# A change to a kernel

A Trainium2 kernel in raw Bass. Each change is traced through the code before it is run; then its result is given, and at the end why.

## The inputs

From the reference program:

~~~python
D_MODEL = 1024
BATCH = 1
SEQ = 256
DEPTH = 1
CHUNK = 64
N_MEM = 256
SB_HEADS = 8
SB_HEAD_DIM = 64
SB_WIDTH = SB_HEADS * SB_HEAD_DIM
SB_BLOCK = 128
CONV_CH = 256
CONV_WIDTH = 31
SSM_CH = 256
SSM_GROUP = 16
SSM_GROUPS = SSM_CH // SSM_GROUP
SSM_STATE = 64
MIX_WIDTH = SB_WIDTH + CONV_CH + SSM_CH
IN_PROJ = 3 * SB_WIDTH + 2 * CONV_CH + SSM_CH
XA_HEADS = 4
XA_HEAD_DIM = D_MODEL // XA_HEADS
XA_WIDTH = XA_HEADS * XA_HEAD_DIM
FFN_HIDDEN = ((int(math.ceil(8 * D_MODEL / 3)) + 255) // 256) * 256
EPS = 1e-6
CTX_LEN = 256
GRID_W = 64
ML_WIDTH = D_MODEL // 2
ML_HEADS = 4
ML_HEAD_DIM = ML_WIDTH // ML_HEADS
ML_CHUNK = 128
GLA_WIDTH = D_MODEL - ML_WIDTH
GLA_HEADS = 4
GLA_DV = GLA_WIDTH // GLA_HEADS
GLA_KEY_WIDTH = GLA_WIDTH // 2
GLA_DK = GLA_KEY_WIDTH // GLA_HEADS
GLA_RANK = 16
GLA_TAU = 16.0
GLA_CHUNK = 64
CONV_W = 3
MIX_WIDTH_2 = ML_WIDTH + GLA_WIDTH
P_TOTAL = sum(PROJ_WIDTHS)
PEER_HEADS = 8
PEER_NKEYS = 128
PEER_TOPK = 16
PEER_QDIM = 256
def setup_inputs(seed=0):
    out = dict(first_inputs(seed))
    for name, value in second_inputs(seed + 1).items():
        if name != "x":
            out[name + "_2"] = value
    return out
def setup_inputs(seed=0):
    import zlib
    import numpy as np
    out = dict(_drawn_inputs(seed))
    spreads = {}
    factors = {'norm_mix_g': 3.025,
     'sb_q_norm_g': 8.0,
     'sb_k_norm_g': 8.0,
     'conv_dw_b': 2.975,
     'conv_ln_g': 5.95,
     'conv_ln_b': 6.282,
     'ssm_lam_re': 8.0,
     'ssm_b_re': 2.695,
     'ssm_c_re': 2.701,
     'branch_norm_g': 3.648,
     'norm_xa_g': 8.0,
     'norm_mem_g': 8.0,
     'xa_q_norm_g': 8.0,
     'xa_k_norm_g': 8.0,
     'norm_ffn_g': 4.634,
     'ctx_2': 2.835,
     'b_mod_2': 4.27,
     'norm1_g_2': 8.0,
     'ml_norm_g_2': 200.0,
     'gla_lr_w2_2': 2.88,
     'gla_alpha_b_2': 21.824,
     'gla_norm_g_2': 41.558,
     'norm2_g_2': 64.0,
     'norm_f_g_2': 24.328,
     'c_ctx_2': 2.979,
     'ml_conv_w_2': 8.0}
    for name, (base, spread) in spreads.items():
        noise = np.random.default_rng([zlib.crc32(name.encode()), seed]).standard_normal(out[name].shape)
        drawn = base * np.exp(spread * noise) if base else spread * noise
        out[name] = jnp.asarray(drawn.astype(out[name].dtype))
    for name, factor in factors.items():
        out[name] = (out[name] * factor).astype(out[name].dtype)
    return out
~~~

## The kernel

This version passes the check below. Parts that the changes do not touch are left out, as marked.

~~~python
from contextlib import ExitStack
import math
import concourse.bass as bass
from concourse import mybir
ALU = mybir.AluOpType
ACT = mybir.ActivationFunctionType
AX = mybir.AxisListType
F32 = mybir.dt.float32
F32R = mybir.dt.float32r
U32 = mybir.dt.uint32
I32 = mybir.dt.int32
P = 128
D = 1024
KD = D // P
T = 256
TB = T // P
EPS = 1e-6
RING, SLOT = 6, 2048
# ... lines 19 to 30 left out
FH = 2816
FB = FH // P
# ... lines 33 to 40 left out
SQUARES_AT = {"mix_sum": 0, "ffn_sum": 4, "lat_sum": 8, "peer_sum": 12}
# ... lines 42 to 55 left out
        self.number, self.bank, self.takers, self.rank = {}, {}, {}, {}
        self.count, self.turn = 0, [0, 0]
        self.takes = {}
        self.in_bank = [None] * 2 * BANKS
    def add(self, key, takers, banked=True, upper=0):
        assert key not in self.number, key
        self.number[key] = self.count
        self.count += 1
        self.takers[key] = takers
        before = None
        if banked:
            b = BANKS * upper + self.turn[upper] % BANKS
            self.turn[upper] += 1
            before, self.in_bank[b] = self.in_bank[b], key
            self.bank[key] = b
        for r in takers:
            self.takes[r] = self.takes.get(r, 0) + 1
            self.rank[key, r] = self.takes[r]
        return before
class Area:
    def __init__(self, ap, size):
        self.ap, self.size, self.at, self.top = ap, size, 0, 0
# ... lines 78 to 92 left out
def program(nc, d):
    plan = Products()
    items, released = [], []
    halves_, halves_released = [], []
    first_items, first_made = [], []
    with ExitStack() as ctx:
# ... lines 99 to 101 left out
        def sem(name):
            return ctx.enter_context(nc.semaphore(name))
        x = sb("x", [P, KD, T])
        par = sb("par", [P, NPAR])
        ones = sb("ones", [P, P])
# ... lines 107 to 123 left out
        split = views("split_", F32R, {**big_parts, **shapes})
        big, ring = whole["big"], whole["ring"]
        places, at = {}, 0
# ... lines 127 to 135 left out
        ps = ctx.enter_context(nc.psum_tensor("ps", [P, 8, 512], F32))
# ... lines 137 to 145 left out
        sq = area.take(KD, T)
        std = area.take(2, 512)
# ... lines 148 to 179 left out
        area.at = first + 0
# ... lines 181 to 183 left out
        area.at = first
# ... lines 185 to 191 left out
        area.at = first
        hid = area.take(FB, T)
        f_both = area.take(2, 2, T)
        assert first == big_parts["head"][1]
        hid_low, hid_high = split["hid_low"], split["hid_high"]
        fh_high, fh_low = (split["ffn_h"][:, i] for i in range(2))
        fw_high, fw_low = (split["ffn_w"][:, i] for i in range(2))
        right = h[:, 0:4, :].rearrange("p (n m) t -> p n m t", m=2)
        area.at = first
# ... lines 201 to 205 left out
        dec = raw.rearrange("p (e d s t) -> p e d s t", e=2, d=2, s=4)
        q_z = raw[:, 0:2048].rearrange("p (j i t) -> p j i t", j=2, i=4)
        att = area.ap[:, first:first + MH * 512].rearrange("p (j d b h t) -> p j d b h t", j=2, d=2, b=2, h=2)
# ... lines 209 to 216 stand in the diff
        la = area.take(4, 512)
        cs = area.take(4, 512)
        gla_sq = la[:, 0:2, :]
# ... lines 220 to 227 left out
        area.at = max(area.at, late + 10 * 512)
# ... lines 229 to 233 left out
        mix2 = area.take(8, T)
        mlh, glh = mix2[:, 0:4], mix2[:, 4:8]
        after_all = area.at
        area.at = late
# ... lines 238 to 242 left out
        area.at = first
# ... lines 244 to 267 left out
        split_slots = split["ring"].rearrange("p s (n w) -> p (s n) w", n=2)
# ... lines 269 to 271 left out
        tokens_place = [t.rearrange("p a k t -> p (a k t)").rearrange("p (n w) -> p n w", n=4) for t in (hh, split["hh"])]
        v_tile, v_low = ([own[:, n, :] for n in range(4, 8)] + [added[:, n, :] for n in range(4)]
                         for own, added in zip((half_slots, split_slots), tokens_place))
        h_high, h_low = split["hh"][:, 0], split["hh"][:, 1]
# ... lines 276 to 278 left out
        memory_high, memory_low = split["hh"][:, 1], split["hh"][:, 0]
        mixed_high, mixed_low = rounded_at(FIRST_HIGH[4]), rounded_at(MIXED)
        query_sq = big[:, QUERY_SQ:QUERY_SQ + KD * T].rearrange("p (k t) -> p k t", k=KD)
# ... lines 282 to 287 stand in the diff
        std_f = idx[:, 0, :]
        h_std = idx[:, 1, :]
        token_sums = half_slots[:, 4:6, :]
        final_sq = half_slots[:, 6:8, :].rearrange("p n w -> p (n w)").rearrange("p (k t) -> p k t", k=KD)
        turned = ps[:, 0:4, :].rearrange("p (b h) (k t) -> p b (h k) t", b=TB, k=4)
        gained = big[:, 0:KD * T].rearrange("p (b k t) -> p b k t", b=TB, k=KD)
        loaded = sem("inputs_loaded")
        in_ring = [sem(f"weights_in_slot{i}") for i in range(RING)]
        made = sem("product_made")
# ... lines 297 to 299 left out
        def flag(name):
            if name not in flags:
                flags[name] = sem(name)
            return flags[name]
# ... lines 304 to 311 left out
        def activation_bank(q):
            return ps[:, plan.bank["psc", 1, q % 2], 0:T]
        def weight_bank(half):
            return ps[:, plan.bank["psc", 1, 2 + half], :]
        def u_before(g):
# ... lines 317 to 324 stand in the diff
            at = first_items[n]
            high = first_high[n % 3 if n < 14 else 3 + (n - 14) % 3]
            return at, ring[:, at % RING, :], high, split["ring"][:, at % RING, :]
# ... lines 328 to 330 left out
        class Steps:
# ... lines 332 to 334 left out
            def link(self, ins):
                self.n += 1
                ins.then_inc(chain[self.name], 1)
# ... lines 338 to 341 left out
            def took(self, key, ins):
                self.taken += 1
                assert plan.rank[key, self.name] == self.taken, key
                ins.then_inc(drained[self.name], 1)
            def after(self, key, taker=None):
                for r in ([taker] if taker else plan.takers[key]):
                    self.eng.wait_ge(drained[r], plan.rank[key, r])
            def wait(self, name, n=1):
                self.eng.wait_ge(flag(name), n)
        def ffn_banks(j):
            return ps[:, 2 * ((j + 1) % 2):2 * ((j + 1) % 2) + 2, :]
        block = ctx.enter_context(nc.Block())
        @block.tensor
        def _(pe):
            open_items = []
            def after(key, taker=None):
                for r in ([taker] if taker else plan.takers[key]):
                    pe.wait_ge(drained[r], plan.rank[key, r])
            def begin(key, *takers, upper=0):
                before = plan.add(key, takers, upper=upper)
                if before is not None:
                    after(before)
                return ps[:, plan.bank[key], :]
            def weights(name, i, width=SLOT):
                n = len(items)
                items.append((name, i, width))
                released.append(None)
                open_items.append(n)
                pe.wait_ge(in_ring[n % RING], landed(n))
                return ring[:, n % RING, 0:width]
# ... lines 372 to 376 left out
            def half_split(n, nk=KD):
                pe.wait_ge(flag("halves_split"), n + 1)
                return (t.rearrange("p (k c) -> p k c", k=nk) for t in half_tiles(n)[1:])
# ... lines 380 to 388 stand in the diff
                        if arriving_ and t == 2:
                            pe.wait_ge(flag(arriving_[1]), k + 1)
                        last = mm(out, w[:, k, :], rhs[:, k, :], first_ and t == 0 and k == 0, t == 2 and k == KD - 1)
                return last
# ... lines 393 to 396 left out
            def mm(out, lhsT, rhs, start=True, stop=True):
                return nc.tensor.matmul(out, lhsT, rhs, start=start, stop=stop, skip_group_check=True)
            def project(key, takers, name, i, rhs, nk=KD, halves=2, n=T, upper=0):
                bank = begin(key, *takers, upper=upper)
                w = weights(name, i, halves * nk * P).rearrange("p (m k c) -> p m k c", m=halves, k=nk)
# ... lines 402 to 406 left out
            def total(key, parts, takers=("act",), n=T, ones_=None, upper=0):
                bank = begin(key, *takers, upper=upper)
                for i, part in enumerate(parts):
                    last = mm(bank[:, 0:n], ones if ones_ is None else ones_, part, i == 0, i == len(parts) - 1)
                last.then_inc(made, 1)
            def tokens(key, takers, w, act, block_, upper=0):
                bank = begin(key, *takers, upper=upper)
# ... lines 414 to 419 stand in the diff
                    after(plan.in_bank[b])
                return ps[:, b, :]
            def part_of_sum(bank, key, i):
                pe.wait_ge(flag("norm_squares"), SQUARES_AT[key] + i + 1)
                for k in (2 * i, 2 * i + 1):
                    last = mm(bank[:, 0:T], ones, sq[:, k, :], k == 0, k == KD - 1)
                return last
            def whole_sum(bank, key, last):
                plan.add(key, ("act",))
                assert ps[:, plan.bank[key], :] == bank
                last.then_inc(made, 1)
# ... lines 431 to 443 left out
            def first_weights(name, i):
# ... lines 445 to 448 left out
                _, _, high, low = first_tiles(n)
# ... lines 450 to 757 left out
                xa_outputs(hd)
            mod_turn(2)
            after(("xo", XH - 1), "act")
# ... lines 761 to 784 stand in the diff
                for b in (2 * ((j + 1) % 2), 2 * ((j + 1) % 2) + 1):
                    if j < 2 and plan.in_bank[b] is not None:
                        after(plan.in_bank[b])
# ... lines 788 to 795 stand in the diff
                    for n, (w, rhs) in enumerate(((high, fh_high), (low, fh_high), (high, fh_low))):
                        if n == 2:
# ... lines 798 to 808 stand in the diff
                            mm(both[:, m, :], high[:, m, k, :], split["ffn_h"][:, :, k, :], k == 0, False)
                        for k in range(KD):
                            last = mm(both[:, m, 0:T], low[:, m, k, :], fh_high[:, k, :], False, k == KD - 1)
                last.then_inc(made, 1)
                release()
                if j == 1:
                    pe.wait_ge(flag("squares_folded"), 1)
                    total("ctx_sum", [sq[:, 0, :]], upper=1)
            after("ctx_sum")
            for j in range(FB // 2):
                weights("ffn_out", j)
                high, low = (w[:, (FB + j) % 3, :].rearrange("p (k c) -> p k c", k=2) for w in (fw_high, fw_low))
                pe.wait_ge(w_split, len(first_items) + FB + j + 1)
                for i in range(2):
                    n = 2 * j + i
                    pe.wait_ge(flag("hid_split"), n + 1)
                    for m in range(KD):
                        c = slice(m * P, (m + 1) * P)
                        last = split_mm(sums[:, m, :], high[:, i, c], low[:, i, c], hid_high[:, n, :], hid_low[:, n, :],
                                        n == 0 and m % 2 == 0, n == FB - 1)
                plan.add(("ffn_out", j), ("dve",) if j == FB // 2 - 1 else (), banked=False)
                last.then_inc(made, 1)
                release()
            sum_bank, gate_bank = ahead_of(0), ahead_of(1)
# ... lines 833 to 845 stand in the diff
            release_half(gates)
            def keys_of(name, n, upper=0):
                for m in range(n):
                    if (name, m) in (("mk", 0), ("mk", 1)):
                        w = first_keys[m]
                        plan.add((name, m), ("act",))
                        bank = ps[:, plan.bank[name, m], :]
                        assert bank == key_banks[m]
                    else:
                        w = next_half("w2_" + name, m // 2, m % 2)
                        bank = begin((name, m), "act", upper=upper)
                        three(bank[:, 0:T], w, ctx_high, ctx_low, True)
                    three(bank[:, T:], w, lat_high, lat_low, False).then_inc(made, 1)
# ... lines 859 to 874 left out
            def values_of(name, b, ws, upper=0):
                bank = begin((name, b), "act", upper=upper)
                high, low = (ctx_high, ctx_low) if b < 2 else (lat_high, lat_low)
# ... lines 878 to 964 left out
            def mix2_sum(i, squares_):
                bank = begin(("mix2_sum", i), "act")
                mm(bank, ones, squares_).then_inc(made, 1)
# ... lines 968 to 1001 left out
            out_banks = []
            for i in range(4):
                b = BANKS + (plan.turn[1] + i) % BANKS
                after(plan.in_bank[b])
# ... lines 1006 to 1050 stand in the diff
                pe.wait_ge(w_split, before_queries + i + 1)
                both = []
                for part in ((0, 1), (2,)):
                    for m in range(2):
                        if part == (0, 1):
                            both.append(begin(("pq", i, m), "act", "dve"))
                        for n in part:
                            if (i, m, n) == (0, 0, 2):
                                pe.wait_ge(flag("query_in_low"), KD + 1)
                            for k in range(KD):
                                if (i, m, n) == (0, 0, 0):
                                    pe.wait_ge(flag("query_in_high"), k + 2)
                                last = mm(both[m][:, 0:T + 2], (high, low, high)[n][:, m, k, :],
# ... lines 1064 to 1199 left out
        def _(sp):
# ... lines 1201 to 1204 left out
            for n, item in enumerate(items):
# ... lines 1206 to 1223 left out
                elif n >= RING:
                    sp.wait_ge(made, released[n - RING])
                sp.dma_start(ring[:, n % RING, 0:width], d[name][i]).then_inc(in_ring[n % RING], 16)
# ... lines 1227 to 1283 left out
        def _(dve):
# ... lines 1285 to 1366 left out
            for i in range(2):
                v.tensor_tensor(trig[:, i], trig[:, i], rot[:, i], ALU.subtract).then_inc(flag("turns_ready"), 1)
# ... lines 1369 to 1374 left out
            def taps(lo, hi):
                for j in range(lo, hi):
                    for a in range(2):
                        src, w = pad[:, a, j:j + T], col("dw_w", 2 * j + a)
                        if j == 0:
                            ins = v.tensor_scalar(conv[:, a, :], src, w, col("dw_b", a), ALU.mult, ALU.add)
                        else:
                            ins = v.scalar_tensor_tensor(conv[:, a, :], src, w, conv[:, a, :], ALU.mult, ALU.add)
                        ins.then_inc(flag("taps_done"), 1)
# ... lines 1384 to 1414 left out
            v.reciprocal(std[:, 0, :], std[:, 0, :]).then_inc(flag("qk_inverse"), 1)
# ... lines 1416 to 1456 left out
            def first_low(*ns):
                for n in ns:
                    _, raw_, high, low = first_tiles(n)
                    s.wait("weights_rounded", n + 1)
                    v.tensor_tensor(low, raw_, high.bitcast(F32), ALU.subtract).then_inc(flag("weights_split"), 1)
# ... lines 1462 to 1467 left out
            v.tensor_tensor(memory_low, other, memory_high.bitcast(F32), ALU.subtract).then_inc(flag("memory_split"), 1)
# ... lines 1469 to 1488 left out
            for key, at, src, n in (("ssm_sum", 0, ys, 2), ("conv_sum", 1, cvo, 2), ("sb_sum", 0, None, 4)):
                r = reciprocal_std(key, T, at)
                first_ = {"ssm_sum": 6, "conv_sum": 4, "sb_sum": 0}[key]
# ... lines 1492 to 1498 left out
            def add_to_x(key, i):
                bank = s.product((key, i))
                two = x[:, 2 * i:2 * i + 2, :].rearrange("p a t -> p (a t)")
                s.took((key, i), v.tensor_tensor(two, two, bank, ALU.add))
            def inverses(name, at):
                s.after(name + "_sum", "act")
                v.reciprocal(std[:, at, 0:T], std[:, at, 0:T]).then_inc(flag(name + "_inverse"), 1)
# ... lines 1506 to 1515 left out
            v.tensor_tensor(mixed_low, mixed, mixed_high.bitcast(F32), ALU.subtract).then_inc(flag("mixed_split"), 1)
# ... lines 1517 to 1525 left out
            for k in range(KD):
                s.wait("h_xa", k + 1)
                v.scalar_tensor_tensor(xq_low[:, k, :], x[:, k, :], col("xa_g", k), xq_high[:, k, :].bitcast(F32),
                                       ALU.mult, ALU.subtract).then_inc(flag("h_xa_low"), 1)
# ... lines 1530 to 1543 left out
            def outputs(hd):
                bank = s.product(("xo", hd))
                s.after(("xo", hd), "act")
                two = slice(2 * hd, 2 * hd + 2)
# ... lines 1548 to 1560 left out
            def ffn_low(n):
                q = n % 3
                s.wait("weights_rounded", len(first_items) + n + 1)
                v.tensor_tensor(fw_low[:, q, :], ring[:, (ffn_at + n) % RING, :], fw_high[:, q, :].bitcast(F32),
                                ALU.subtract).then_inc(flag("weights_split"), 1)
# ... lines 1566 to 1583 left out
            s.wait("ffn_h_high_ready", KD)
            v.tensor_tensor(fh_low, h, fh_high.bitcast(F32), ALU.subtract).then_inc(flag("ffn_h_split"), 1)
# ... lines 1586 to 1602 left out
            for j in range(FB):
                both = f_both[:, j % 2]
                dve.wait_ge(made, number(("ffn", j)))
                left = ffn_banks(j)[:, :, 0:T]
                if j:
# ... lines 1608 to 1610 left out
                    v.tensor_tensor(both, both, both_r, ALU.mult).then_inc(flag("ffn_normed"), 1)
# ... lines 1612 to 1619 left out
                v.tensor_tensor(hid[:, j, :], both[:, 1, :], both[:, 0, :], ALU.mult).then_inc(flag("hid_ready"), 1)
# ... lines 1621 to 1636 left out
            def half_low(*ns):
                for n in ns:
                    raw_, high, low = half_tiles(n)
                    s.wait("halves_high", n + 1)
                    v.tensor_tensor(low, raw_, high.bitcast(F32), ALU.subtract).then_inc(flag("halves_split"), 1)
            s.wait("ctx_high_ready")
            v.tensor_tensor(ctx_low, other, ctx_high.bitcast(F32), ALU.subtract).then_inc(flag("ctx_split"), 1)
            half_low(0)
            dve.wait_ge(made, number(("ffn_out", FB // 2 - 1)))
            for i in range(4):
                two = x[:, 2 * i:2 * i + 2, :]
# ... lines 1648 to 1655 left out
            def lat_remainder(k):
                s.wait("lat_high_ready", k + 1)
                v.scalar_tensor_tensor(lat_low[:, k, :], h[:, k, :], mod[:, 0, k, 0:1], lat_high[:, k, :].bitcast(F32),
                                       ALU.add, ALU.subtract).then_inc(flag("lat_split"), 1)
# ... lines 1660 to 1690 left out
            v.tensor_tensor(gd[:, T:], i_gate[:, T:], f_sum[:, T:], ALU.subtract).then_inc(flag("gate_rows_ready"), 1)
# ... lines 1692 to 1698 left out
            v.tensor_tensor(rows2[:, 0], f_sum[:, T:], m_row, ALU.subtract).then_inc(flag("m_rows_ready"), 1)
# ... lines 1700 to 1839 left out
            for i in range(4):
# ... lines 1841 to 1854 left out
                for n, c in enumerate(order[:3]):
                    last = v.scalar_tensor_tensor(st[:, i, order[n + 1], :], st[:, i, c, :], e_end[:, i, 4 + c:5 + c],
                                                  add(4 + c), ALU.mult, ALU.add)
                    if n == 0:
                        link(last)
# ... lines 1860 to 1876 stand in the diff
                    last = v.scalar_tensor_tensor(mix2[:, c, :], mix2[:, c, :], g_, r[:, j * T:(j + 1) * T], ALU.mult, ALU.mult)
                link(last)
# ... lines 1879 to 1894 stand in the diff
                                ALU.subtract).then_inc(flag("weights_split"), 1)
            query_low(0)
            query_low(1)
            s.wait("query_in_high", 1)
            v.tensor_tensor(query_low_in[:, :, T:], mod[:, 3], query_high_in[:, :, T:].bitcast(F32), ALU.subtract)\
                .then_inc(flag("query_in_low"), 1)
            for i in range(4):
                bank = s.product(("mix2_out", i))
# ... lines 1903 to 1906 left out
                s.took(("mix2_out", i), last)
# ... lines 1908 to 1934 left out
            for k in range(KD):
                s.wait("h_high_ready", k + 1)
                v.scalar_tensor_tensor(h_low[:, k, :], h[:, k, :], mod[:, 3, k, 0:1], h_high[:, k, :].bitcast(F32),
                                       ALU.add, ALU.subtract).then_inc(flag("h_split"), 1)
# ... lines 1939 to 1944 left out
            def low_of(kind, c, q):
                low, tile, high = (u_low[:, q, :], u_tile[:, q, :], u_high[q]) if kind == "u" else \
                    (v_low[q], v_tile[q], v_high[q % 4])
                dve.wait_ge(flag(kind + "_high_ready"), c + 1)
                v.tensor_tensor(low, tile, high.bitcast(F32), ALU.subtract).then_inc(flag(kind + "_split"), 1)
# ... lines 1950 to 2007 left out
            dve.wait_ge(made, emptied(RING - 1))
# ... lines 2009 to 2034 left out
            def low_weighted(c, q):
                dve.wait_ge(flag("w_high_ready"), c + 1)
                v.tensor_tensor(w_low[:, q, :], weighted_[:, q, :], w_high[:, q, :].bitcast(F32), ALU.subtract).then_inc(e_ready, 1)
# ... lines 2038 to 2079 left out
        def _(act):
# ... lines 2081 to 2083 left out
                return a_(dst, src, ACT.Square)
            def std_of(key, count, n=T, at=0, added=eps):
                bank = s.product(key)
                s.took(key, a_(std[:, at, 0:n], bank[:, 0:n], ACT.Sqrt, bias=added[:, :], scale=1.0 / count))
# ... lines 2088 to 2093 stand in the diff
            a_(sm[:, 0, :], cols("log_dt"), ACT.Exp).then_inc(flag("ssm_dt_ready"), 1)
            s.wait("ssm_a_ready")
            a_(sm[:, 4, :], sm[:, 1, :], ACT.Exp)
            def squares_by_pair(key, added, behind=None):
                for i in range(4):
                    added(i)
                    pair = slice(2 * i, 2 * i + 2)
                    squares(sq[:, pair, :], x[:, pair, :]).then_inc(flag("norm_squares"), 1)
# ... lines 2102 to 2105 left out
            std_of("mix_sum", D)
# ... lines 2107 to 2113 left out
            a_(trig[:, 0], trig[:, 1], ACT.Copy, bias=0.25).then_inc(flag("turns_scaled"), 1)
            def mod_row(r):
# ... lines 2116 to 2118 left out
                a_(mod_rows[:, r % 2, :], mod_sum[:, r, :], ACT.Copy).then_inc(flag("mod_rows_ready"), 1)
            s.wait("mem_loaded", 16)
            squares(sq, other).then_inc(flag("squares_ready"), 1)
# ... lines 2122 to 2141 left out
            a_(sm[:, 21, 0:1], sm[:, 0, 0:1], ACT.Copy).then_inc(flag("squares_ready"), 1)
# ... lines 2143 to 2151 left out
            a_(memory_high, other, ACT.Copy).then_inc(flag("memory_split"), 1)
# ... lines 2153 to 2158 left out
            def round_first(*ns):
                for n in ns:
                    at, raw_, high, _ = first_tiles(n)
                    act.wait_ge(in_ring[at % RING], landed(at))
# ... lines 2163 to 2168 left out
                    a_(high, raw_, ACT.Copy).then_inc(flag("weights_rounded"), 1)
            round_first(0)
            def conv_out():
                s.after("pw2", "dve")
                squares(sq[:, 4:6, :], cvo).then_inc(flag("branch_squares_ready"), 1)
# ... lines 2174 to 2197 left out
            squares(sq[:, 6:8, :], ys).then_inc(flag("branch_squares_ready"), 1)
# ... lines 2199 to 2221 left out
            a_(sm[:, 21, 0:1], sm[:, 0, 0:1], ACT.Copy).then_inc(flag("branch_squares_ready"), 1)
# ... lines 2223 to 2226 left out
            squares(sq, xk).then_inc(flag("squares_ready"), 1)
            for n, part in enumerate((slice(6, 8), slice(4, 6), slice(0, 4))):
                s.wait("mixed_ready", n + 1)
                a_(mixed_high[:, part, :], mixed[:, part, :], ACT.Copy).then_inc(flag("mixed_split"), 1)
# ... lines 2231 to 2235 left out
            for i in range(4):
# ... lines 2237 to 2241 left out
                for k in (2 * i, 2 * i + 1):
                    a_(xq_high[:, k, :], x[:, k, :], ACT.Copy, scale=col("xa_g", k)).then_inc(flag("h_xa"), 1)
# ... lines 2244 to 2257 left out
            a_(xs[:, 0, 0:1], eps[:, :], ACT.Copy).then_inc(flag("squares_ready"), 1)
# ... lines 2259 to 2283 left out
            ffn_at = items.index(("ffn_in", 0, SLOT))
            def ffn_high(n):
                at = ffn_at + n
                act.wait_ge(in_ring[at % RING], 16 * (at // RING + 1))
                if n >= 3:
                    act.wait_ge(made, number(("ffn", n - 3) if n - 3 < FB else ("ffn_out", n - 3 - FB)))
                a_(fw_high[:, n % 3, :], ring[:, at % RING, :], ACT.Copy).then_inc(flag("weights_rounded"), 1)
# ... lines 2291 to 2293 left out
                s.after(("xa_out", i), "dve")
            def scaled_high(i):
                pair = slice(2 * i, 2 * i + 2)
# ... lines 2297 to 2303 stand in the diff
                if j == 1:
                    s.wait("ffn_h_split")
                if j >= 3:
                    s.after(("ffn", j - 2), "dve")
                act.wait_ge(made, number(("ffn", j)))
                s.took(("ffn", j), a_(right[:, j % 2], ffn_banks(j)[:, :, T:], ACT.Copy))
            for j in range(FB):
# ... lines 2311 to 2318 left out
                a_(hid_high[:, j, :], hid[:, j, :], ACT.Copy).then_inc(flag("hid_high_ready"), 1)
                if j == 1:
                    std_of("ctx_sum", D, T, 1)
                if j + 1 < FB:
                    copy_right(j + 1)
            for n in range(FB + 3, FB + FB // 2):
                ffn_high(n)
            def half_high(*ns):
                for n in ns:
                    raw_, high, _ = half_tiles(n)
                    act.wait_ge(flag(f"half_in_slot{HALF_SLOTS[n % 5]}"), 16 * (n // 5 + 1))
                    a_(high, raw_, ACT.Copy).then_inc(flag("halves_high"), 1)
            s.wait("other_ready", 2)
            act.wait_ge(made, released[max(n for n in range(items.index(None)) if n % RING == RING - 1)])
            a_(ctx_high, other, ACT.Copy).then_inc(flag("ctx_high_ready"), 1)
            half_high(0, 1)
            squares_by_pair("lat_sum", lambda i: s.wait("x_added", i + 1) if i < 3 else
# ... lines 2336 to 2342 stand in the diff
            half_high(3, 4)
            bank = s.product("gates")
            a_(g_rows[:, 0], bank[0:36, :], ACT.Identity, bias=col("ig_b", 0, 36))
# ... lines 2346 to 2439 left out
            out_gate("mo", 1, ACT.Sigmoid)
            half_high(26, 27, 28)
            out_gate("gr", 0, ACT.Silu)
# ... lines 2443 to 2468 stand in the diff
            queries_at = items.index(("peer_wq", 0, SLOT))
            def query_high(n):
                at = queries_at + n
                act.wait_ge(in_ring[at % RING], landed(at))
                if n >= 3:
# ... lines 2474 to 2482 stand in the diff
                for k in (2 * i, 2 * i + 1):
                    a_(query_high_in[:, k, 0:T], x[:, k, :], ACT.Copy, scale=gain[:, 2, k:k + 1])\
                        .then_inc(flag("query_in_high"), 1)
            for i in range(4):
                pair = slice(2 * i, 2 * i + 2)
                squares(sq[:, pair, :], x[:, pair, :]).then_inc(flag("norm_squares"), 1)
# ... lines 2489 to 2491 left out
            def high_u(c, q, i, first_=False):
                act.wait_ge(flag(f"u_in{q}"), 16 * (i + 1))
                if first_:
# ... lines 2495 to 2497 left out
                a_(u_high[q], u_tile[:, q, :], ACT.Copy).then_inc(flag("u_high_ready"), 1)
            def high_v(c, q, uses, first_=False):
# ... lines 2500 to 2502 left out
                a_(v_high[q % 4], v_tile[q], ACT.Copy).then_inc(flag("v_high_ready"), 1)
            def high_weighted(c, q, first_=False):
# ... lines 2505 to 2507 left out
                a_(w_high[:, q, :], weighted_[:, q, :], ACT.Copy).then_inc(flag("w_high_ready"), 1)
# ... lines 2509 to 2525 left out
            def keep_weights(t, n, half):
                act.wait_ge(w_made, n + 1)
                a_(g_all[:, t:t + 4, :], weight_bank(half).rearrange("p (t e) -> p t e", e=NE), ACT.Copy).then_inc(w_read, 1)
# ... lines 2529 to 2604 left out
        def _(pool):
# ... lines 2606 to 2612 left out
            g.memset(ones[:, :], 1.0).then_inc(ready, 1)
# ... lines 2614 to 2708 left out
def lay_out(i):
# ... lines 2710 to 2713 left out
    two = lambda a: np.concatenate([a, a]).reshape(P, 1)
# ... lines 2715 to 2785 left out
~~~

## The check

Each version is built for the chip and then run in the instruction-level simulator with its race detector on. The run must end, and the outputs must be finite and agree with the reference within bounds. A version can fail by a data race, a semaphore race, a deadlock, NaN or inf, wrong values, a read of memory that it has not written, or a refusal by the build. The simulator fills memory that was never written with NaN and refuses most reads of bytes that still belong to an earlier tile.

## Change 1, to the kernel above

~~~diff
--- before.py
+++ after.py
@@ -209,8 +209,6 @@
         out_g = raw[:, 2048:4096].rearrange("p (k t) -> p k t", k=KD)
         lat_high, lat_low = split["head"][:, 0:KD * T].rearrange("p (k t) -> p k t", k=KD), split["hh"][:, 1]
         ctx_high, ctx_low = split["ring"][:, RING - 1, :].rearrange("p (k t) -> p k t", k=KD), split["hh"][:, 0]
-        mix2_high, mix2_low = lat_low, ctx_low
-        out_high = [split["head"][:, 0:SLOT]] + [split["ffn_h"][:, i].rearrange("p k t -> p (k t)") for i in range(2)]
         ml_sq = mq_t.rearrange("p a t -> p (a t)").rearrange("p (i n) -> p i n", i=2)
         mv = area.take(4, 512)
         gv = area.take(4, 512)
@@ -282,6 +280,7 @@
         xq_high, xq_low = split["hh"][:, 1], split["hh"][:, 0]
         xo_high, xo_low = rounded_at(XO_HIGH), rounded_at(XO_LOW)
         mod_sum, mod_turned = ps[:, 4:7, :], ps[:, 7, 0:96]
+        tile_bank = ps[:, 7, P:P + T]
         act_in, weighted_ = half_slots[:, 0:4, 2 * T:3 * T], half_slots[:, 0:4, T:2 * T]
         w_parts = split_slots[:, 0:4, 0:2 * T]
         w_high, w_low = w_parts[:, :, 0:T], w_parts[:, :, T:2 * T]
@@ -317,8 +316,6 @@
             return G_AT + g * (U_AT - G_AT) // (T // 8)
         def emptied(slot):
             return released[max(n for n in range(len(items)) if n % RING == slot)]
-        def out_low(i):
-            return split["ring"][:, (items.index(("w2_out", 0, SLOT)) + i) % RING, :]
         def landed(n):
             return 16 * sum(1 for m in range(n % RING, n + 1, RING) if m >= len(items) or items[m] is not None)
         def first_tiles(n):
@@ -380,9 +377,11 @@
             def release_half(*ns):
                 for n in ns:
                     halves_released[n] = plan.count
-            def three(out, n, high, low, first_, arriving_=None):
+            def three(out, n, high, low, first_, arriving_=None, between=None):
                 w_high_, w_low_ = half_split(n)
                 for t, (w, rhs) in enumerate(((w_high_, high), (w_low_, high), (w_high_, low))):
+                    if between and t == 1:
+                        between()
                     for k in range(KD):
                         if arriving_ and t == 0:
                             pe.wait_ge(flag(arriving_[0]), k + 1)
@@ -414,6 +413,15 @@
                 for k in range(KD):
                     last = mm(bank, act[:, k, block_ * P:(block_ + 1) * P], w[k // 4][:, k % 4, :], k == 0, k == KD - 1)
                 last.then_inc(made, 1)
+            def tile_sums(first_, last_):
+                for k in range(first_, last_):
+                    j = k % 4
+                    last = mm(tile_bank[32 * j:32 * j + 32, :], ones[:, 0:32], sq[:, k, :], k < 4, k >= 4)
+                if last_ == KD:
+                    last.then_inc(flag("tiles_summed"), 1)
+            def sum_of_tiles(bank, n, at):
+                pe.wait_ge(flag("tiles_copied"), n)
+                return mm(bank[:, 0:T], ones, std[:, at, T:])
             def ahead_of(n):
                 b = (plan.turn[0] + n) % BANKS
                 if plan.in_bank[b] is not None:
@@ -761,24 +769,11 @@
             for i in range(4):
                 project_split(("xa_out", i), ("dve",), "xa_wo", i, xo_high, xo_low, None,
                               lambda: after(("xo", XH - 1), "dve"))
-                if i == 1:
-                    bank = ahead_of(2)
-                if i:
-                    part_of_sum(bank, "ffn_sum", i - 1)
+                if i >= 2:
+                    pe.wait_ge(flag("norm_squares"), SQUARES_AT["ffn_sum"] + 2 * i - 2)
+                    tile_sums(4 * i - 8, 4 * i - 4)
+            sum_bank = begin("ffn_sum", "act")
             w_split = flag("weights_split")
-            def first_item(m, k):
-                pe.wait_ge(flag("ffn_h_high_ready"), k + 1)
-                return mm(first_both[:, m, 0:T], first_weights_[:, m, k, :], fh_high[:, k, :], k == 0, False)
-            for b in (2, 3):
-                after(plan.in_bank[b])
-            first_both = ffn_banks(0)
-            weights("ffn_in", 0)
-            first_weights_ = fw_high[:, 0, :].rearrange("p (m k c) -> p m k c", m=2, k=KD)
-            pe.wait_ge(w_split, len(first_items) + 1)
-            for k in range(6):
-                for m in range(2):
-                    first_item(m, k)
-            whole_sum(bank, "ffn_sum", part_of_sum(bank, "ffn_sum", 3))
             for j in range(FB):
                 if j >= 2:
                     after(("ffn", j - 2))
@@ -788,8 +783,7 @@
                     plan.in_bank[b] = ("ffn", j)
                 plan.add(("ffn", j), ("act", "dve") if j else ("dve",), banked=False)
                 both = ffn_banks(j)
-                if j:
-                    weights("ffn_in", j)
+                weights("ffn_in", j)
                 high, low = (w[:, j % 3, :].rearrange("p (m k c) -> p m k c", m=2, k=KD) for w in (fw_high, fw_low))
                 pe.wait_ge(w_split, len(first_items) + j + 1)
                 if j == 0:
@@ -798,11 +792,12 @@
                             pe.wait_ge(flag("ffn_h_split"), 1)
                         for m in range(2):
                             for k in range(KD):
-                                if n == 0:
-                                    if k >= 6:
-                                        first_item(m, k)
-                                    continue
-                                last = mm(both[:, m, 0:T], w[:, m, k, :], rhs[:, k, :], False, n == 2 and k == KD - 1)
+                                if n == 0 and m == 0:
+                                    pe.wait_ge(flag("ffn_h_high_ready"), k + 1)
+                                last = mm(both[:, m, 0:T], w[:, m, k, :], rhs[:, k, :], n == 0 and k == 0,
+                                          n == 2 and k == KD - 1)
+                        if n == 0:
+                            sum_of_tiles(sum_bank, 1, 0).then_inc(made, 1)
                 else:
                     for m in range(2):
                         for k in range(KD):
@@ -833,13 +828,13 @@
             gates = next_half("gates", 0, 0)
             pe.wait_ge(flag("ctx_split"), 1)
             three(gate_bank[:, 0:T], gates, ctx_high, ctx_low, True)
-            for i in range(4):
-                last = part_of_sum(sum_bank, "lat_sum", i)
-            whole_sum(sum_bank, "lat_sum", last)
-            key_banks, first_keys = [ahead_of(1), ahead_of(2)], []
+            pe.wait_ge(flag("norm_squares"), SQUARES_AT["lat_sum"] + 4)
+            tile_sums(0, KD)
+            key_banks, first_keys = [ahead_of(2), ahead_of(3)], []
             for m in range(2):
                 first_keys.append(next_half("w2_mk", 0, m))
-                three(key_banks[m][:, 0:T], first_keys[m], ctx_high, ctx_low, True)
+                three(key_banks[m][:, 0:T], first_keys[m], ctx_high, ctx_low, True, None,
+                      lambda: m == 0 and whole_sum(sum_bank, "lat_sum", sum_of_tiles(sum_bank, 2, 0)))
             plan.add("gates", ("act", "dve"))
             assert ps[:, plan.bank["gates"], :] == gate_bank
             three(gate_bank[:, T:], gates, lat_high, lat_low, False, ("lat_high_ready", "lat_split")).then_inc(made, 1)
@@ -1006,45 +1001,22 @@
                 out_banks.append(ps[:, b, :])
             items.append(None)
             released.append(None)
-            out_w = [weights("w2_out", i) for i in range(4)][3].rearrange("p (m k c) -> p m k c", m=2, k=KD)
-            out_parts = [[t.rearrange("p (m k c) -> p m k c", m=2, k=KD) for t in (out_high[i], out_low(i))] for i in range(3)]
-            before_outs = len(first_items) + FB + FB // 2
-            def out_pair(i, w, rhs, pair, first_=False, last_=False):
-                for m in range(2):
-                    for k in (2 * pair, 2 * pair + 1):
-                        ins = mm(out_banks[i][:, m * T:(m + 1) * T], w[:, m, k, :], rhs[:, k, :],
-                                 first_ and m == 0 and k == 0, last_ and k == KD - 1)
-                return ins
-            def whole_out(pair):
-                return out_pair(3, out_w, mix2, pair, pair == 0, pair == 3)
-            for pair in range(4):
-                if pair == 0:
-                    pe.wait_ge(flag("mix2_ready"), 1)
-                    whole_out(0)
-                    after(("go", 0))
-                    mix2_sum(2, gla_sq[:, 0])
-                pe.wait_ge(flag("mix2_high_ready"), pair + 1)
-                for i in range(3):
-                    if pair == 0:
-                        pe.wait_ge(w_split, before_outs + i + 1)
-                    for n in range(2):
-                        out_pair(i, out_parts[i][n], mix2_high, pair, pair == 0 and n == 0)
-                    if pair == 0 and i == 0:
-                        after(("go", 1))
-                        mix2_sum(3, gla_sq[:, 1])
-                if pair in (1, 2):
-                    whole_out(pair)
-                pe.wait_ge(flag("mix2_split"), pair + 1)
-                for i in range(3):
-                    last = out_pair(i, out_parts[i][0], mix2_low, pair, False, pair == 3)
-                    if pair == 3:
+            out_w = [weights("w2_out", i).rearrange("p (m k c) -> p m k c", m=2, k=KD) for i in range(4)]
+            for k in range(KD):
+                if k in (1, 3):
+                    after(("go", k // 2))
+                    mix2_sum(2 + k // 2, gla_sq[:, k // 2])
+                if k % 2 == 0:
+                    pe.wait_ge(flag("mix2_ready"), k // 2 + 1)
+                for i in range(4):
+                    for m in range(2):
+                        last = mm(out_banks[i][:, m * T:(m + 1) * T], out_w[i][:, m, k, :], mix2[:, k, :],
+                                  k == 0 and m == 0, k == KD - 1)
+                    if k == KD - 1:
                         plan.add(("mix2_out", i), ("dve",), upper=1)
                         last.then_inc(made, 1)
-            last = whole_out(3)
-            plan.add(("mix2_out", 3), ("dve",), upper=1)
-            last.then_inc(made, 1)
             release()
-            before_queries = before_outs + 3
+            before_queries = len(first_items) + FB + FB // 2
             for i in range(PH):
                 weights("peer_wq", i)
                 high, low = (w[:, i % 3, :].rearrange("p (m k c) -> p m k c", m=2, k=KD) for w in (fw_high, fw_low))
@@ -1860,17 +1832,8 @@
                     else:
                         s.took(("add", i, c % 2), last)
                         s.after(("add", i, c % 2))
-            outs_at = items.index(("w2_out", 0, SLOT))
-            before_outs = len(first_items) + FB + FB // 2
-            def mix2_rest(i):
-                two = slice(2 * i, 2 * i + 2)
-                s.wait("mix2_high_ready", i + 1)
-                v.tensor_tensor(mix2_low[:, two, :], mix2[:, two, :], mix2_high[:, two, :].bitcast(F32), ALU.subtract)\
-                    .then_inc(flag("mix2_split"), 1)
             for i in range(4):
                 r = reciprocal_std(("mix2_sum", i), 512, i % 2)
-                if i == 3:
-                    mix2_rest(2)
                 for j in range(2):
                     c = 2 * i + j
                     g_ = col("ml_g", c) if c < 4 else col("gla_g", c - 4)
@@ -1879,16 +1842,8 @@
                 s.after(("mo", i) if i < 2 else ("gr", i - 2), "act")
                 two = slice(2 * i, 2 * i + 2)
                 v.tensor_tensor(mix2[:, two, :], mix2[:, two, :], out_g[:, two, :], ALU.mult).then_inc(flag("mix2_ready"), 1)
-                if i == 1:
-                    for n in range(3):
-                        s.wait("weights_rounded", before_outs + n + 1)
-                        v.tensor_tensor(out_low(n), ring[:, (outs_at + n) % RING, :], out_high[n].bitcast(F32),
-                                        ALU.subtract).then_inc(flag("weights_split"), 1)
-                    mix2_rest(0)
-                    mix2_rest(1)
-            mix2_rest(3)
             queries_at = items.index(("peer_wq", 0, SLOT))
-            before_queries = before_outs + 3
+            before_queries = len(first_items) + FB + FB // 2
             def query_low(n):
                 s.wait("weights_rounded", before_queries + n + 1)
                 v.tensor_tensor(fw_low[:, n % 3, :], ring[:, (queries_at + n) % RING, :], fw_high[:, n % 3, :].bitcast(F32),
@@ -2088,6 +2043,9 @@
             def copy_out(key, dst, src=None, scale=1.0):
                 bank = s.product(key)
                 s.took(key, a_(dst, bank if src is None else src(bank), ACT.Copy, scale=scale))
+            def copy_tiles(n, at):
+                s.wait("tiles_summed", n)
+                a_(std[:, at, T:], tile_bank, ACT.Copy).then_inc(flag("tiles_copied"), 1)
             def halves(bank):
                 return bank.rearrange("p (a t) -> p a t", a=2)
             act.wait_ge(loaded, 16)
@@ -2297,7 +2255,8 @@
                 s.wait("h_ffn", 2 * i + 2)
                 a_(fh_high[:, pair, :], h[:, pair, :], ACT.Copy).then_inc(flag("ffn_h_high_ready"), 2)
             squares_by_pair("ffn_sum", xa_out_added, scaled_high)
-            std_of("ffn_sum", D, T, 0)
+            copy_tiles(1, 0)
+            std_of("ffn_sum", 32 * D, T, 0)
             s.wait("ctx_loaded", 16)
             squares(sq, other).then_inc(flag("squares_ready"), 1)
             def copy_right(j):
@@ -2336,7 +2295,8 @@
                             s.after(("ffn_out", FB // 2 - 1), "dve"))
             half_high(2)
             act.dma_start(lr_w, d["lr_w"]).then_inc(flag("lr_loaded"), 16)
-            std_of("lat_sum", D, T, 0)
+            copy_tiles(2, 0)
+            std_of("lat_sum", 32 * D, T, 0)
             for k in range(KD):
                 s.wait("h_lat", k + 1)
                 a_(lat_high[:, k, :], h[:, k, :], ACT.Identity, bias=mod[:, 0, k, 0:1]).then_inc(flag("lat_high_ready"), 1)
@@ -2443,26 +2403,11 @@
             for i in range(2):
                 std_of(("mix2_sum", i), P, 512, i)
             out_gate("gr", 1, ACT.Silu)
-            outs_at = items.index(("w2_out", 0, SLOT))
-            def out_high_of(n):
-                at = outs_at + n
-                act.wait_ge(in_ring[at % RING], landed(at))
-                a_(out_high[n], ring[:, at % RING, :], ACT.Copy).then_inc(flag("weights_rounded"), 1)
-            def round_mix2(i):
-                s.wait("mix2_ready", i + 1)
-                a_(mix2_high[:, 2 * i:2 * i + 2, :], mix2[:, 2 * i:2 * i + 2, :], ACT.Copy)\
-                    .then_inc(flag("mix2_high_ready"), 1)
-            out_high_of(0)
-            out_high_of(1)
-            round_mix2(0)
             for pair in range(2):
                 two = glh[:, 2 * pair:2 * pair + 2, :]
                 bank = s.product(("go", pair))
                 a_(two, halves(bank), ACT.Copy)
                 s.took(("go", pair), squares(gla_sq[:, pair], bank))
-                if pair == 0:
-                    out_high_of(2)
-                    round_mix2(1)
             for i in range(2, 4):
                 s.wait("mix2_ready", i - 1)
                 std_of(("mix2_sum", i), P, 512, i % 2)
@@ -2474,9 +2419,8 @@
                     act.wait_ge(made, number(("pq", n - 3, 1)))
                 a_(fw_high[:, n % 3, :], ring[:, at % RING, :], ACT.Copy).then_inc(flag("weights_rounded"), 1)
             query_high(0)
-            round_mix2(2)
             query_high(1)
-            round_mix2(3)
+            s.wait("mix2_ready", 4)
             a_(query_high_in[:, :, T:], mod[:, 3], ACT.Copy).then_inc(flag("query_in_high"), 1)
             for i in range(4):
                 s.after(("mix2_out", i), "dve")
~~~

### Trace

1. Hunks, in order.
   - Views: `mix2_high`, `mix2_low`, `out_high` and `out_low` go. `tile_bank = ps[:, 7, 128:384]` comes.
   - `three` gains `between`. `tile_sums` and `sum_of_tiles` are new, with flags `tiles_summed` and `tiles_copied`.
   - xa_out/ffn on PE: squares are summed in four column tiles of bank 7; `ffn_sum` moves into `("ffn", 0)`.
   - Latent sum on PE: the same scheme, placed inside the first key product.
   - w2_out on PE: four fp32 products instead of three split ones and one whole.
   - DVE: `mix2_rest` and the low weights go; `before_queries` drops by 3.
   - ACT: `copy_tiles`, counts of `32 * D`, and removal of `out_high_of` and `round_mix2`.

2. Arithmetic of the tile sums. k=0 writes partitions 0:32 with start, k=3 writes 96:128 with start, k=4 adds to 0:32, and k=7 adds to 96:128. Each of 32 rows in quadrant j holds the column sum of `sq` for k=j and k=j+4. `ones` over all 128 partitions then gives 32 times the wanted sum, and `std_of(..., 32 * D, T, 0)` scales by 1/(32·1024). The values agree.

3. Could one quadrant's start erase another's sum? The Trainium skill's PSUM page puts the clear at one bank by the quadrants written. Four starts hit four different quadrants, so k=4..7 find their bits set. Output starts 0/32/64/96 with 32 columns are legal column tiles, the contraction is 128, and `ones` and `sq` lie in SBUF.

4. Waits of the first use. `SQUARES_AT["ffn_sum"]` is 4. At i=2 the wait is 4+4-2=6, which means pairs 0 and 1, and `tile_sums(0, 4)` reads k=0..3. At i=3 the wait is 8, and `tile_sums(4, 8)` follows. Pair 3 needs `("xa_out", 3)` taken by DVE, and that product is issued earlier in the same trip. No cycle appears.

5. What else lives in bank 7? `mod_turned` is columns 0:96, last written by `mod_turn(2)` before the loop. Columns 128:384 miss it, but a DVE or ACT read of it while PE writes the bank would be a collision. The wait for 6 implies ACT squared pairs 0 and 1 after `s.after(("xa_out", i), "dve")`, so it covers every DVE read standing before the second xa_out addition. The reader of `mod_turned` is in lines left out; no collision can be read from the print.

6. Copy and reuse. `copy_tiles(1, 0)` waits `tiles_summed` 1, incremented by the matmul at k=7; matmuls complete in program order. It writes `std[:, 0, 256:512]`, 256 columns, beside the `std[:, 0, 0:256]` that `std_of` writes. PE reads it after `tiles_copied` 1. `squares(sq, other)` comes after `std_of("ffn_sum", ...)` on ACT, hence after PE finished with `sq`. The second copy follows the first PE read by way of `made` for the first sum.

7. Bank of `ffn_sum`. The old `ahead_of(2)` after xa_out 1 skipped xa_out 2 and 3; the new `begin` after xa_out 3 gives the same bank. The old code opened banks 2 and 3 with starts while that partial sum was live, so a correct result there required bank 0 or 1. Item j=0 waits only on owners of banks 2 and 3. Item j=1 waits on `ffn_sum` through `in_bank`, after the sum was issued in j=0.

8. Numbering. `begin("ffn_sum")` takes N and `("ffn", 0)` takes N+1. `sum_of_tiles(...).then_inc(made, 1)` stands after n=0, the other increment after n=2. The order of increments matches. Before the sum, PE needs `ffn_h_high_ready` 8 and `w_split` for item 0. The old code also needed that weight before its sum, and ACT supplies the highs through `squares_by_pair(..., scaled_high)` before `copy_tiles`. In the j=0 loop, m=0 waits k+1 for each k, so m=1 needs none. Start at k=0 for m=0 and m=1 hits separate banks.

9. Latent sum. The wait is `SQUARES_AT["lat_sum"] + 4` = 12. The last pair of squares waits `s.after(("ffn_out", FB // 2 - 1), "dve")`, so `sums` in banks 4..7 have been read before bank 7 is started anew. `key_banks` become `ahead_of(2), ahead_of(3)` because `lat_sum` is no longer added first: t+2 and t+3 as before, with `gates` at t+1. The assertions hold. The lambda reads `m` while its own trip runs, so it fires only at m=0.

10. Does the sum now wait for something that waits for it? PE needs `halves_split` 2 for half 1 before `lat_sum`. ACT has `half_high(0, 1)` ahead of the latent squares, which is early enough. DVE's visible `half_low(0)` covers half 0; the call for half 1 is in lines left out, either before or after the inverse that needs `lat_sum`. If after, there would be a deadlock. The printed lines do not show one.

11. Later writers of bank 7. PE waits `tiles_copied` 2 in `sum_of_tiles` before any later upper-bank product, so ACT's read is over although `in_bank` does not know of it. The intervening products use lower banks. In the first use nothing on PE writes bank 7 between the tile sums and `tiles_copied` 1.

12. w2_out. k=0 waits `mix2_ready` 1; k=1 emits `mix2_sum` 2 after `go` 0; k=2 waits 2; k=3 emits sum 3; k=4 waits 3; k=6 waits 4. Each sum is issued before the readiness that depends on it. ACT takes `go` 0 and 1 with no wait on the removed flags. Start at k=0, m=0 clears the bank, and m=1 overwrites onto clear bits. At k=7 four keys are added and incremented in the order i=0..3. Both operands are fp32, which the old `whole_out` already used.

13. Removed waits. Three rounded and three low increments vanish, and `before_queries` drops by 3 on PE and DVE alike. ACT's `query_high` increments start at that count. `round_mix2(3)` carried `mix2_ready` 4, kept by `s.wait("mix2_ready", 4)` before `query_high_in` is written. Releases of the four items still follow the last product, so SP cannot reload a slot under a read.

14. Forecast. No fault follows from the printed lines. The riskiest new access is the tile write and copy in bank 7, closed by the `norm_squares` waits before it and `pe.wait_ge(flag("tiles_copied"), n)` after it. The remaining doubts are DVE's unseen place for half 1 (deadlock) and the unseen reader of `mod_turned` (bank conflict). A pass is expected.

Verdict before the run: it passes the check (chance of passing: 69 in 100).

### Result

The version passed the check. It also gave the right result on a Trainium2 chip.

## Why change 1 passed

A near version deadlocked:

~~~text
DeadlockException: Deadlock detected!
simulate(): machine quiescent with 57 timeline(s) still parked — deadlock:
  core 0 I-11180: parked on SemWait { wait: SyncWait { sync_type: semaphore, id: 142, ant_name: Some("tiles_summed"), wait_mode: sem_ge_imm, wait_value: Some(2), wait_reg: None }, receive_overhead_ns: 8 }
  core 0 I-12778: parked on SemWait { wait: SyncWait { sync_type: semaphore, id: 119, ant_name: Some("squares_ready"), wait_mode: sem_ge_imm, wait_value: Some(5), wait_reg: None }, receive_overhead_ns: 35 }
[cut]
~~~

From that version to this one:

~~~diff
--- before.py
+++ after.py
@@ -798,5 +798,5 @@
                                           n == 2 and k == KD - 1)
                         if n == 0:
-                            sum_of_tiles(sum_bank, 2, 0).then_inc(made, 1)
+                            sum_of_tiles(sum_bank, 1, 0).then_inc(made, 1)
                 else:
                     for m in range(2):
@@ -835,5 +835,5 @@
                 first_keys.append(next_half("w2_mk", 0, m))
                 three(key_banks[m][:, 0:T], first_keys[m], ctx_high, ctx_low, True, None,
-                      lambda: m == 0 and whole_sum(sum_bank, "lat_sum", sum_of_tiles(sum_bank, 3, 0)))
+                      lambda: m == 0 and whole_sum(sum_bank, "lat_sum", sum_of_tiles(sum_bank, 2, 0)))
             plan.add("gates", ("act", "dve"))
             assert ps[:, plan.bank["gates"], :] == gate_bank
@@ -2256,5 +2256,5 @@
                 a_(fh_high[:, pair, :], h[:, pair, :], ACT.Copy).then_inc(flag("ffn_h_high_ready"), 2)
             squares_by_pair("ffn_sum", xa_out_added, scaled_high)
-            copy_tiles(2, 0)
+            copy_tiles(1, 0)
             std_of("ffn_sum", 32 * D, T, 0)
             s.wait("ctx_loaded", 16)
@@ -2296,5 +2296,5 @@
             half_high(2)
             act.dma_start(lr_w, d["lr_w"]).then_inc(flag("lr_loaded"), 16)
-            copy_tiles(3, 0)
+            copy_tiles(2, 0)
             std_of("lat_sum", 32 * D, T, 0)
             for k in range(KD):
~~~

The new handshake could most easily break in its counts. `tile_sums` increments `tiles_summed` only under `if last_ == KD:`. The feed-forward norm calls it as (0, 4) and (4, 8) and the latent norm as (0, 8), so the semaphore reads 1 and then 2. `copy_tiles(1, 0)` and `copy_tiles(2, 0)` wait for exactly these values. Each copy adds one to `tiles_copied`, which `sum_of_tiles(sum_bank, 1, 0)` and the later call with 2 await.

The near version shifts all four numbers up by one. ACT waits at `copy_tiles(2, 0)` for a second sum, while PE waits for `tiles_copied` 2 before going on to the latent sum that would supply it. The message shows `tiles_summed` with `wait_value: Some(2)`; I-11180 is likely that ACT copy. I-12778, parked on `squares_ready` 5, is likely a follower: the printed increments of that semaphore make `squares(sq, other)` after `std_of("ffn_sum", 32 * D, T, 0)` the fifth, and it sits behind the parked copy.

The rule comes from the code and the message: a wait must not ask for an increment issued only after it. The values hold by the PSUM page: a start clears only its bank and quadrant, so four tiles can share bank 7, and `32 * D` cancels the 32 equal rows. The near version on a chip: not run.

The trace in hindsight. The forecast was right. Step 6 decided it, with steps 4 and 9: the waits recount to 6, 8 and 12, the completed sums to 1 and 2, and the copies to the same. Steps 2 and 3 close the arithmetic and the four quadrants. 

Steps 5 and 10 rested on left-out lines, the reader of `mod_turned` and the place of DVE's low half 1. The pass settles the second, since a deadlock there would have stopped the run. For the first, the simulator reported no race with its detector on, but nothing printed says that it checks for bank conflicts; on the chip, only that the result was right is known. Step 7 inferred the sum's bank from the passing kernel.

To carry over. When a reduction is moved into a reused bank behind a new two-way semaphore handshake, count the increments that actually fire before each wait, one per completed sum and not one per call, and match both directions at every use.
